# A change to a kernel

A Trainium2 kernel in raw Bass. Each change is traced through the code before it is run; then its result is given, and at the end why.

## The inputs

From the reference program:

~~~python
D_MODEL = 1024
BATCH = 1
SEQ = 256
DEPTH = 2
HEAD_DIM = 64
A_HEADS = 8
B_HEADS = 4
C_HEADS = 4
A_WIDTH = A_HEADS * HEAD_DIM
B_WIDTH = B_HEADS * HEAD_DIM
C_WIDTH = C_HEADS * HEAD_DIM
MIX_WIDTH = A_WIDTH + B_WIDTH + C_WIDTH
MOBA_BLOCK = 256
MOBA_TOPK = 3
MOBA_QCHUNK = 128
RET_CHUNK = 256
MLSTM_CHUNK = 128
PAD_MULT = 256
CONV_K = 4
RMS_EPS = 1e-6
HEAD_NORM_EPS = 1e-5
ROPE_BASE = 10000.0
SPLIT_SIZES = [A_WIDTH] * 4 + [B_WIDTH] * 4 + [C_WIDTH] * 5 + [C_HEADS, C_HEADS]
N_IN = sum(SPLIT_SIZES)
DEPTH_2 = 1
GRID_W = 64
D_MIX = D_MODEL
N_Q_HEADS = 8
N_KV_HEADS = 2
GQA_GROUP = N_Q_HEADS // N_KV_HEADS
ATTN_W = N_Q_HEADS * HEAD_DIM
KV_W = N_KV_HEADS * HEAD_DIM
LRU_W = D_MIX - ATTN_W
LRU_BLOCKS = 8
LRU_BW = LRU_W // LRU_BLOCKS
LRU_C = 8.0
CONV_W = 4
CONV_PAD_L = 2
ROPE_THETA = 10000.0
ROPE_HALF = HEAD_DIM // 2
Q_BLOCK = 128
N_EXPERTS = 32
TOP_K = 4
D_FF = D_MODEL
SWIGLU_ALPHA = 1.702
SWIGLU_LIMIT = 7.0
MOE_BLOCK = 256
NORM_EPS = 1e-5
def setup_inputs(seed=0):
    out = dict(first_inputs(seed))
    for name, value in second_inputs(seed + 1).items():
        if name != "x":
            out[name + "_2"] = value
    return out
def setup_inputs(seed=0):
    import zlib
    import numpy as np
    out = dict(_drawn_inputs(seed))
    spreads = {}
    factors = {'b_gate_2': 8.0, 'b_up_2': 24.172, 'b_down_2': 8.0}
    for name, (base, spread) in spreads.items():
        noise = np.random.default_rng([zlib.crc32(name.encode()), seed]).standard_normal(out[name].shape)
        drawn = base * np.exp(spread * noise) if base else spread * noise
        out[name] = __import__('jax').numpy.asarray(drawn.astype(out[name].dtype))
    for name, factor in factors.items():
        out[name] = (out[name] * factor).astype(out[name].dtype)
    return out
~~~

## The kernel

This version passes the check below. Parts that the changes do not touch are left out, as marked.

~~~python
from contextlib import ExitStack
import numpy as np
import concourse.bass as bass
from concourse import mybir
F32 = mybir.dt.float32
I32 = mybir.dt.int32
U32 = mybir.dt.uint32
ALU = mybir.AluOpType
ACT = mybir.ActivationFunctionType
AX = mybir.AxisListType.X
P = 128
D = 1024
S = 256
TC = S // P
KC = D // P
HD = 64
DEPTH = 2
A_HEADS, B_HEADS, C_HEADS = 8, 4, 4
# ... lines 19 to 21 left out
E = 32
TOPK = 4
T = 32
Q = P // T
QD = D // Q
# ... lines 27 to 31 left out
SCALE = HD ** -0.5
# ... lines 33 to 40 left out
TR_L, PJ_L, SC_L = 16, 18, 27
ARG_L, RES_L, POW_L = 8, 10, 4
OUT_L = 4
PJ_0, OUT_0 = 5, 2
# ... lines 45 to 49 left out
MAX_BLOCKS = 64
PACK_DOWNS, PACK_COUNT = 64, 512
TABLE = MAX_BLOCKS + S // T
# ... lines 53 to 67 left out
        at = inward // 2 if inward % 2 == 0 else pairs - 1 - inward // 2
# ... lines 69 to 71 left out
def shape_constants():
# ... lines 73 to 107 left out
    t["slot_iota"] = np.tile(np.arange(T, dtype=f), (P, Q))
    t["iota64"] = np.tile(np.arange(TABLE, dtype=f), (P, 1))
# ... lines 110 to 117 left out
    at, pos = {}, 0
    for k, v in t.items():
        at[k] = (pos, v.shape[1])
        pos += v.shape[1]
    return np.concatenate([v.astype(f) for v in t.values()], 1), at
def build(nc, ins, out):
    consts_at = ins["consts_at"]
    ctx = ExitStack()
    with ctx:
        def sb(name, shape, dt=F32):
            return ctx.enter_context(nc.sbuf_tensor(name, shape, dt))
        def sem(name):
            return ctx.enter_context(nc.semaphore(name))
# ... lines 131 to 136 left out
        const = sb("const", [P, ins["consts"].shape[1]])
        def K(name):
            a, n = consts_at[name]
            return const[:, a:a + n]
        ident, ones = K("ident"), K("ones")
# ... lines 142 to 144 left out
        xn = sb("xn", [P, TC, D])
        hT = before(1, 0, (KC, S))
# ... lines 147 to 151 left out
        roww = sb("roww", [P, D])
        qkw = sb("qkw", [P, 2, HD])
        brout = sb("brout", [P, E])
        small = sb("small", [P, 256])
        wr = sb("wr", [P, KC, E])
        mem1 = sb("mem1", [P, 8 * S])
# ... lines 158 to 162 left out
        vC = sb("vC", [P, TC, C_HEADS, HD + 1])
# ... lines 164 to 184 left out
        free_at = consts_at["swap"][0]
# ... lines 186 to 208 left out
        top_at = sb("top_at", [P, TC, 8], U32)
# ... lines 210 to 213 left out
        at = [0]
        def piece(*shape):
            n = int(np.prod(shape))
            a = mem2[:, at[0]:at[0] + n]
            at[0] += n
            return a if len(shape) == 1 else a.rearrange("p (c n) -> p c n", c=shape[0])
        logits, mask, expL, gates = (piece(TC, E) for _ in range(4))
        top, top_atf, place = piece(TC, 8), piece(TC, 8), piece(TC, E)
        negL, rsum = piece(TC), piece(TC)
        nblk, ncum, packed_high, packed_low = (piece(E) for _ in range(4))
        slot_at, slot_gate = piece(TC, TABLE), piece(TC, TABLE)
# ... lines 225 to 230 stand in the diff
        gates_down = const[2 * E:3 * E, free_at + D:free_at + D + S]
        xs_sb, xT, hT_sb, y_sb = (mem1[:, QD * i:QD * (i + 1)] for i in range(4))
        h_sb, g_sb = (mem1[0:2 * T, 512 * i:512 * (i + 1)] for i in (2, 3))
        hT_all = x_mem[:, SLOT:SLOT + HIDDEN * QD]
        u_sb, tanh_g = (const[0:2 * T, free_at + D + 512 * i:free_at + D + 512 * (i + 1)] for i in range(2))
# ... lines 236 to 242 stand in the diff
        spread, at_spot, earlier = (in_use[0:E, 128 + E * i:128 + E * (i + 1)] for i in range(3, 6))
        over_of = in_use[0:2 * E, 128 + 6 * E:128 + 6 * E + S // T]
        key_col, rank, spot = (in_use[0:2 * E, 128 + 6 * E + S // T + i:129 + 6 * E + S // T + i] for i in range(3))
        weight_slot = [ring[:, n, :] for n in range(8)] + [x_mem5[:, 0:SLOT]]
        assert len(weight_slot) == RING
# ... lines 248 to 254 stand in the diff
        x_in, consts_in = [sem(f"x_in{c}") for c in range(TC)], sem("consts_in")
        rows_in = sem("rows_in")
        ident_in = sem("ident_in")
        params_in, roww_in = sem("params_in"), sem("roww_in")
        w_in_slot = [sem(f"w_in_slot{i}") for i in range(SLOTS + 2)]
        expert_in = [sem(f"expert_in{i}") for i in range(RING)]
        half_used, down_used = sem("half_used"), sem("down_used")
        banks_clear = sem("banks_clear")
        load_begun = sem("load_begun")
        x_ready, xh_ready, sq_ready = sem("x_ready"), sem("xh_ready"), sem("sq_ready")
        xn_ready = sem("xn_ready")
        xw_ready = sem("xw_ready")
        tr_ready, tr_used = sem("tr_ready"), sem("tr_used")
        pj_ready, pj_used = sem("pj_ready"), sem("pj_used")
        sc_ready, sc_used = sem("sc_ready"), sem("sc_used")
        out_ready = sem("out_ready")
        act_arg, act_res = sem("act_arg"), sem("act_res")
        pow_arg, pow_res = sem("pow_arg"), sem("pow_res")
        probs_ready = sem("probs_ready")
        decay_ready, decay_squared = sem("decay_ready"), sem("decay_squared")
        qkC_ready, rotB_ready = sem("qkC_ready"), sem("rotB_ready")
        yC_ready, yB_ready = sem("yC_ready"), sem("yB_ready")
        fills = sem("fills")
        dve_step = sem("dve_step")
        xc_ready, lru_w_in, lru_w_zero = sem("xc_ready"), sem("lru_w_in"), sem("lru_w_zero")
        qk_ready, lru_ready, y2_ready = sem("qk_ready"), sem("lru_ready"), sem("y2_ready")
        bias_in, bdown_in, wr_in = sem("bias_in"), sem("bdown_in"), sem("wr_in")
        mask_ready, gates_ready, count_ready = sem("mask_ready"), sem("gates_ready"), sem("count_ready")
# ... lines 283 to 288 stand in the diff
               "selg", "gt", "gt_out", "bsel", "bias", "out", "weighted")}
        class Steps:
            def __init__(self, eng, s, base=0):
                self.eng, self.s, self.base, self.n = eng, s, base, 0
            def go(self, i):
                i.then_inc(self.s, 1)
                self.n += 1
            def wait(self):
                self.eng.wait_ge(self.s, self.base + self.n)
            def do(self, i):
                self.go(i)
                self.wait()
# ... lines 301 to 324 left out
        def _(sp):
            sp.dma_start(x[:, 0, :], ins["x"][0, 0:P, :]).then_inc(x_in[0], 16)
            sp.dma_start(const[:, 0:2 * P], ins["consts"][:, 0:2 * P]).then_inc(ident_in, 16)
            def load(slot, dst, src):
                sp.dma_start(dst, src).then_inc(w_in_slot[slot], 16)
# ... lines 330 to 332 left out
            def slot_free(turn, l):
                if turn >= SLOTS:
                    sp.wait_ge(pj_ready, l * PJ_L + (PJ_0 + 2 * (turn - SLOTS + 1)))
                elif turn in (3, 4):
                    sp.wait_ge(out_ready, l * OUT_L + (OUT_0 - 4 + turn))
                else:
                    sp.wait_ge(pj_ready, l * PJ_L + [1, 3, 5, 0, 0, 1][turn])
                sp.sem_inc(load_begun, 1)
            for l in range(DEPTH):
                w_in, w_out = ins["w_in"][l], ins["w_out"][l]
                for turn in range(LAYER_TURNS - 1):
# ... lines 344 to 348 left out
                    if l == 0 and turn == 2:
                        sp.dma_start(const[:, 2 * P:], ins["consts"][:, 2 * P:]).then_inc(consts_in, 16)
                    if l == 0 and turn == 3:
                        for dst, src in param_loads:
                            sp.dma_start(dst, src).then_inc(params_in, 16)
# ... lines 354 to 361 left out
            def load_turn(e, at, n):
                name, h = (GATE_UP_LOADS + DOWN_LOADS)[at]
                src = ins[name][0, e, 512 * h:512 * (h + 1), :]
                sp.dma_start(weight_slot[n % RING], src.rearrange("a (p c) n -> p (a c n)", p=P)).then_inc(expert_in[n % RING], 16)
# ... lines 366 to 371 left out
                return (e + 1, at) if at < 4 else (e, at)
            def free_before_experts(n):
                if n < 4:
                    sp.wait_ge(pj_ready, PJ_0 + DEPTH * PJ_L + [4, 4, 6, 16][n])
                elif n < 6:
                    sp.wait_ge(out_ready, OUT_0 + OUT_L * DEPTH + n)
# ... lines 378 to 384 stand in the diff
            for n in range(RING):
                free_before_experts(n)
                sp.sem_inc(load_begun, 1)
                e, at = load_of(n)
                load_turn(slice(e, e + 1), at, n)
            def reload(one, first_n, turns):
                through, expert = {}, {}
                for n in range(first_n, first_n + turns):
# ... lines 393 to 395 left out
                    if at < 2:
                        sp.wait_ge(half_used, through[e])
                    elif at < 4:
                        sp.wait_ge(ex["g"], through[e])
                    elif at == 4:
                        sp.wait_ge(down_used, through[e])
                    else:
                        sp.wait_ge(ex["y"], through[e] + 1)
                    sp.sem_inc(load_begun, 1)
# ... lines 405 to 414 left out
            sp.wait_ge(count_ready, 5)
# ... lines 416 to 419 left out
            for h in range(2):
                part = slice(512 * h, 512 * (h + 1))
                sp.wait_ge(xn_ready, 2 * DEPTH + 3 + h + 1)
                sp.dma_start(out[0, P:2 * P, part], xn[:, 1, part]).then_inc(out_done, 16)
            sp.wait_ge(out_done, 16 * 3)
        @block.gpsimd
        def _(pool):
            def load(dst, src, s):
                pool.dma_start(dst, src).then_inc(s, 16)
            pool.memset(vC[:, :, :, HD:HD + 1], 1.0).then_inc(fills, 1)
# ... lines 430 to 434 left out
            def power(at, n):
                pow_count[0] += 1
                pool.wait_ge(pow_arg, pow_count[0])
                pool.tensor_tensor(small[:, 32 + at:32 + at + n], small[:, at:at + n], minus_half[:, 0:n],
                                   ALU.pow).then_inc(pow_res, 1)
# ... lines 440 to 451 left out
            pool.wait_ge(x_ready, 2 * DEPTH + 4)
            load(roww[:, :], ins["norm2_g_2"][0].partition_broadcast(P), roww_in)
            power2(20)
            pool.wait_ge(y2_ready, 2)
            load(bias[0:E, :], ins["b_gate_2"][0], bias_in)
            load(bias[E:2 * E, :], ins["b_up_2"][0], bias_in)
# ... lines 458 to 463 stand in the diff
                at = pool.value_load(hid_at[0:1, bass.ds(j + 1, 1)], min_val=0, max_val=(HIDDEN - 1) * QD)
                pool.wait_ge(ex["ht_out"], j + 3)
                pool.wait_ge(ex["y"], j + 1)
                pool.tensor_copy(hT_sb, hT_all[:, bass.ds(at, QD)]).then_inc(ex["hs"], 1)
            pool.wait_ge(count_ready, 5)
# ... lines 469 to 473 left out
        def _(act):
# ... lines 475 to 484 left out
            for l in range(DEPTH):
# ... lines 486 to 502 left out
                for c in range(TC):
# ... lines 504 to 509 left out
                    half_square(x, c, 1, xn, 64).then_inc(sq_ready, 1)
# ... lines 511 to 569 left out
            for c in range(TC):
# ... lines 571 to 577 left out
                half_square(xn, c, 1, unread[1], 68).then_inc(sq_ready, 1)
# ... lines 579 to 585 left out
            A(lam(1), lam(0), ACT.Exp).then_inc(act_res, 1)
# ... lines 587 to 599 left out
            for d in range(2):
                for g in range(2):
                    for h in range(2):
                        b = unit2(6 + 4 * d + 2 * g + h)
                        for j in range(2):
                            c = 2 * h + j
                            i = A(gate[d][g][:, c, :], b[:, S * j:S * (j + 1)], ACT.Tanh, scale=0.5,
                                  bias=half_b[:, 8 * g + 4 * d + c:8 * g + 4 * d + c + 1])
# ... lines 608 to 613 left out
            def exponentials(pair):
                act.wait_ge(act_arg, DEPTH * ARG_L + SCORES_ARG[pair])
                for j in range(2):
                    for c in range(TC):
                        n = 2 * j + c
                        i = A(p2[:, 2 * (pair % 2) + j, S * c:S * (c + 1)], score_banks(pair)[j][:, S * c:S * (c + 1)], ACT.Exp,
                              scale=SCALE, bias=neg2[:, 4 * (pair % 2) + n:4 * (pair % 2) + n + 1],
                              accum_out=sum2[:, 4 * (pair % 2) + n:4 * (pair % 2) + n + 1])
                i.then_inc(act_res, 1)
            for d in range(2):
                arg2()
                A(decay2[d][:, :, :], gate[d][0][:, :, :], ACT.Exp).then_inc(decay_ready, 1)
# ... lines 626 to 634 left out
            decay_square(1)
            exponentials(3)
            for d in range(2):
                act.wait_ge(act_arg, DEPTH * ARG_L + ONE_MINUS_ARG[d])
                A(gate[d][0][:, :, :], gate[d][0][:, :, :], ACT.Sqrt, scale=-1.0).then_inc(act_res, 1)
            for n, (dst, src) in enumerate(((sqA, ao), (sqL, gate[0][0]))):
# ... lines 641 to 658 stand in the diff
            act.wait_ge(count_ready, 5)
            def turned_hidden(j, src=HTB):
                at = act.value_load(hid_at[0:1, bass.ds(j, 1)], min_val=0, max_val=(HIDDEN - 1) * QD)
# ... lines 662 to 669 stand in the diff
                act.wait_ge(ex["ht"], j + 1)
                A(xT, XTB, ACT.Copy).then_inc(ex["xt_out"], 1)
                turned_hidden(j)
                act.wait_ge(ex["gc"], j + 1)
                A(tanh_g, g_sb, ACT.Tanh, scale=SWIGLU_ALPHA / 2).then_inc(ex["eg"], 1)
            blocks = act.value_load(n_total[0:1, 0:1], min_val=E, max_val=MAX_BLOCKS - 1)
# ... lines 676 to 678 left out
            unread = ring[:, 0, 0:2 * D].rearrange("p (n d) -> p n d", n=4)
# ... lines 680 to 686 left out
            act.wait_ge(pow_res, DEPTH * POW_L + 6)
# ... lines 688 to 692 left out
            act.dma_start(out[0, 0:P, :], xn[:, 0, :]).then_inc(out_done, 16)
        @block.tensor
        def _(pe):
            mm = nc.tensor.matmul
# ... lines 697 to 711 left out
            def causal_scores(b, stationary, moving, r):
                mm(b[:, 0:S], stationary[r:r + HD, 0:P], moving[r:r + HD, :], start=True, stop=True)
                return mm(b[:, S:CAUSAL], stationary[r:r + HD, P:S], moving[r:r + HD, P:S], start=True, stop=True,
                          skip_group_check=True)
            pe.sem_inc(pj_ready, PJ_0)
            pe.sem_inc(out_ready, OUT_0)
# ... lines 718 to 720 left out
            tp(TR[1][:, 0:n], rows[0:n, :], ident[0:n, 0:n]).then_inc(tr_ready, 1)
            def turn_chunk(banks, c):
                for n in range(2):
# ... lines 724 to 726 left out
                    i.then_inc(tr_ready, 1)
            for l in range(DEPTH):
# ... lines 729 to 732 left out
                def tr(u):
                    pe.wait_ge(tr_used, l * TR_L + max(u, 1))
# ... lines 735 to 757 left out
                def a_turn(pair):
                    pe.wait_ge(probs_ready, l * 4 + (pair + 1))
                    for h in (2 * pair, 2 * pair + 1):
# ... lines 761 to 763 left out
                        i.then_inc(tr_ready, 1)
                def a_out(pair):
                    b = sc([14, 17, 24, 25][pair])
                    pe.wait_ge(tr_used, l * TR_L + [9, 11, 13, 16][pair])
# ... lines 768 to 774 left out
                pe.wait_ge(xn_ready, 2 * l + 1)
                turn_chunk(tr, 0)
                pe.wait_ge(tr_used, l * TR_L + 3)
# ... lines 778 to 781 left out
                pe.wait_ge(xn_ready, 2 * l + 2)
                turn_chunk(tr, 1)
                project(pj(0), w, 0, n, range(4, KC)).then_inc(pj_ready, 1)
                pe.wait_ge(tr_used, l * TR_L + 5)
# ... lines 786 to 820 left out
                for c in range(TC):
                    b = sc(8 + c)
                    for h in range(C_HEADS):
                        o = b[:, (HD + 1) * h:(HD + 1) * (h + 1)]
                        lhs = [wC[:, h, 0:P]] if c == 0 else [wC[:, h, P:S], wC[:, h, S:CAUSAL]]
                        for s, w in enumerate(lhs):
                            i = mm(o, w, vC[:, s, h, :], start=(s == 0), stop=(s == len(lhs) - 1),
                                   skip_group_check=True)
# ... lines 829 to 841 left out
                for c in range(2):
                    b = sc(18 + c)
                    for j in range(2):
                        i = mm(b[:, S * j:S * (j + 1)], K("swap"), rawB[:, 2 * c + j, :], start=True, stop=True,
                               skip_group_check=True)
# ... lines 847 to 873 left out
                for c in range(TC):
                    for h in range(B_HEADS):
                        o = b[:, 256 * c + HD * h:256 * c + HD * (h + 1)]
                        lhs = [sB[:, h, 0:P]] if c == 0 else [sB[:, h, P:S], sB[:, h, S:CAUSAL]]
                        for s, w in enumerate(lhs):
                            i = mm(o, w, vgB[:, s, HD * h:HD * (h + 1)], start=(s == 0), stop=(s == len(lhs) - 1),
                                   skip_group_check=True)
# ... lines 881 to 904 left out
            tr_n = [2 + DEPTH * TR_L]
            def tr2(u=0):
                pe.wait_ge(tr_used, tr_n[0] - 1)
                tr_n[0] += 1
                return TR[tr_n[0] % 2]
# ... lines 910 to 921 left out
            pe.wait_ge(xn_ready, 2 * DEPTH + 1)
            turn_chunk(tr2, 0)
            pe.wait_ge(tr_used, tr_n[0])
# ... lines 925 to 928 left out
            pe.wait_ge(xn_ready, 2 * DEPTH + 2)
            turn_chunk(tr2, 1)
            project(pj2(0), w, 0, n, range(4, KC)).then_inc(pj_ready, 1)
            pe.wait_ge(tr_used, tr_n[0])
# ... lines 933 to 957 left out
            for chunks in ((4,), (0, 1), (2, 3)):
# ... lines 959 to 962 left out
                i.then_inc(tr_ready, 1)
            pe.wait_ge(tr_used, tr_n[0])
# ... lines 965 to 967 left out
            def turn2(pair):
                pe.wait_ge(probs_ready, DEPTH * 4 + pair + 1)
                for j in range(2):
# ... lines 971 to 975 left out
                    i.then_inc(tr_ready, 1)
            def out2(pair):
                pe.wait_ge(tr_used, tr_n[0])
# ... lines 979 to 984 left out
                i.then_inc(tr_ready, 1)
            w = [slot_cols(4, 512), slot_cols(5, 512)]
            def attn_rows(ks, first, chunks=range(TC)):
                pe.wait_ge(y2_ready, 1 if first else 2)
# ... lines 989 to 1009 left out
            attn_rows((1, 3), False).then_inc(out_ready, 1)
            def lru_rows(n):
# ... lines 1012 to 1014 left out
                i.then_inc(out_ready, 1)
            sums = tr2()
            assert sums is LB[3]
            def square_sums(s, sq):
                pe.wait_ge(act_res, DEPTH * RES_L + SQUARE_RES[s])
                for c in range(TC):
                    for k in range(LC):
                        i = mm(sums[:, 2 * s + c:2 * s + c + 1], sq[:, k, P * c:P * (c + 1)], ones[:, 0:1], start=(k == 0),
                               stop=(k == LC - 1), skip_group_check=True)
                return i
            square_sums(0, sqA)
            pe.wait_ge(lru_ready, 1)
            lru_rows(0)
            square_sums(1, sqL).then_inc(tr_ready, 1)
            lru_rows(1)
# ... lines 1030 to 1036 stand in the diff
            def pairs_of(a):
                return a.rearrange("s (p c) -> s p c", c=2)
            def gather(dst):
                for c in range(TC):
                    for q in range(Q):
                        i = mm(pairs_of(dst[quarter[q], 0:QD]), sel[:, c, :], contracted(xn[:, c, :], q), start=(c == 0),
                               stop=(c == TC - 1), skip_group_check=True)
                return i
# ... lines 1045 to 1066 left out
            def biases():
                for q in range(Q):
                    of = slice(E * (q // 2), E * (q // 2 + 1))
                    i = mm(gate_up_bank(q), bsel[of, :], bias[of, 512 * (q % 2):512 * (q % 2 + 1)], start=True, stop=False,
                           skip_group_check=True)
                i.then_inc(ex["bias"], 1)
            def add_up(turn):
                for q in range(Q):
                    c = (q + turn) % 2
                    half = slice(QD * (q % 2), QD * (q % 2 + 1))
                    i = mm(OUT[2 * c + q // 2][:, half], gT[quarter[q], P * c:P * (c + 1)], y_sb[quarter[q], :],
                           start=False, stop=False, skip_group_check=True)
                return i
            def turn_rows(c):
                pe.wait_ge(x_ready, 2 * DEPTH + 5 + c)
                for n in range(2):
                    if c:
# ... lines 1084 to 1109 stand in the diff
            before = K("tri")
            counts, totals = PJ[0], PJ[1]
            mm(counts[:, 0:E], before, mask[:, 0, :], start=True, stop=True)
            mm(counts[:, E:2 * E], ones, mask[:, 0, :], start=True, stop=False, skip_group_check=True)
            mm(counts[:, E:2 * E], before, mask[:, 1, :], start=False, stop=True, skip_group_check=True).then_inc(out_ready, 1)
            mm(totals[:, 0:E], ones, mask[:, 0, :], start=True, stop=False, skip_group_check=True)
            mm(totals[:, 0:E], ones, mask[:, 1, :], start=False, stop=True, skip_group_check=True)
            for m in range(2):
                for c in range(TC):
# ... lines 1119 to 1131 stand in the diff
            pe.wait_ge(ex["xs_out"], 1)
            turn_tokens2(UB, xs_sb).then_inc(ex["xt"], 1)
            pe.wait_ge(first_ready, 1)
            pe.wait_ge(earlier_ready, 1)
            b = tr2()
            for m in range(2):
                i = mm(b[E * m:E * (m + 1), 0:1], earlier, blocks_of[0:E, :], start=True, stop=True, skip_group_check=True)
            i.then_inc(tr_ready, 1)
            b = tr2()
# ... lines 1141 to 1144 left out
            mm(b[0:1, S + E:S + 2 * E], K("expert_no")[0:E, :], at_spot, start=True, stop=True,
               skip_group_check=True).then_inc(tr_ready, 1)
# ... lines 1147 to 1151 left out
            b = tr2()
            for n, src in enumerate((placeT, gatesT)):
                for c in range(TC):
                    o = TABLE * (2 * n + c)
                    i = mm(b[:, o:o + TABLE], src[:, P * c:P * (c + 1)], of_expert[0:E, :], start=True, stop=True,
                           skip_group_check=True)
            i.then_inc(tr_ready, 1)
# ... lines 1159 to 1165 stand in the diff
                return i
            def gate_up(downs, j, weights):
                pe.wait_ge(ex["xt_out"], j + 1)
                gate_up_product(weights(0), weights(1), 0, range(4)).then_inc(half_used, 1)
                pe.wait_ge(ex["sel"], j + 2)
                pe.wait_ge(ex["gt_out"], downs + 1)
                gather(XGB).then_inc(ex["xs"], 1)
                gate_up_product(weights(2), weights(3), 1, range(4)).then_inc(ex["g"], 1)
                pe.wait_ge(ex["y_out"], downs + 1)
                pe.wait_ge(ex["xs_out"], j + 2)
# ... lines 1176 to 1182 left out
                pe.sem_inc(banks_clear, 1)
                biases()
            def down(last, j, weights):
                pe.wait_ge(ex["selg"], j * TC + TC)
                pe.wait_ge(ex["xs_out"], last + 1)
                pe.wait_ge(ex["gt_out"], j + 1)
# ... lines 1189 to 1191 left out
                pe.wait_ge(ex["y_out"], j + 1)
                pe.sem_inc(banks_clear, 1)
# ... lines 1194 to 1206 left out
            def gate_up_then_down(e, one, at, rounds):
# ... lines 1208 to 1212 left out
                first = before_e + downs
# ... lines 1214 to 1229 left out
            pe.sem_inc(banks_clear, 1)
# ... lines 1231 to 1242 left out
            pe.wait_ge(ex["bias"], blocks + 1)
# ... lines 1244 to 1246 left out
            pe.sem_inc(banks_clear, 1)
# ... lines 1248 to 1250 left out
            pe.wait_ge(ex["y_out"], blocks + 1)
            pe.wait_ge(ex["gt_out"], blocks + 1)
# ... lines 1253 to 1256 left out
        def _(v):
            tt, ts, stt = v.tensor_tensor, v.tensor_scalar, v.scalar_tensor_tensor
            def bc(a, n):
                return a.unsqueeze(2).to_broadcast([a.shape[0], a.shape[1], n])
            for c in range(TC):
                v.wait_ge(x_in[c], 16)
                v.sem_inc(x_ready, 1)
            st = Steps(v, dve_step)
            n_sq, n_pow, n_tr = [0], [0], [1]
            def powered(i):
                i.then_inc(pow_arg, 1)
                n_pow[0] += 1
                v.wait_ge(pow_res, n_pow[0])
            def tr2():
                n_tr[0] += 1
                v.wait_ge(tr_ready, n_tr[0])
                return TR[n_tr[0] % 2]
            def tr2_done(i):
                i.then_inc(tr_used, 1)
            def mean_square(c):
                n_sq[0] += 1
                v.wait_ge(sq_ready, n_sq[0])
                stt(out=small[:, c:c + 1], in0=small[:, 64 + 2 * c:65 + 2 * c], scalar=RMS_EPS,
                    in1=small[:, 65 + 2 * c:66 + 2 * c], op0=ALU.add, op1=ALU.add).then_inc(pow_arg, 1)
            def normalised(c):
                n_pow[0] += 1
                v.wait_ge(pow_res, n_pow[0])
# ... lines 1284 to 1300 left out
            for l in range(DEPTH):
# ... lines 1302 to 1393 left out
                tri = K("tri").unsqueeze(1).unsqueeze(1).to_broadcast([P, C_HEADS, 2, P])
# ... lines 1395 to 1613 left out
            v.wait_ge(pow_res, n_pow[0])
# ... lines 1615 to 1646 left out
            def weighted(src, key, chunks, first, ready):
                for n, c in enumerate(chunks):
                    i = ts(yT[:, first + c, :], src[:, c, :], col(key, c), None, ALU.mult)
                    i.then_inc(ready, 1) if n == len(chunks) - 1 else st.go(i)
            def maxima2(pair):
# ... lines 1652 to 1656 left out
                st.wait()
# ... lines 1658 to 1688 left out
            v.wait_ge(tr_used, n_tr[0])
# ... lines 1690 to 1705 left out
            v.sem_inc(tr_used, 1)
# ... lines 1707 to 1711 left out
            st.wait()
# ... lines 1713 to 1718 left out
            v.sem_inc(tr_used, 1)
            def add_rows(bank, n, at, last=False):
                c, part = n // 2, slice(512 * (n % 2), 512 * (n % 2 + 1))
                i = stt(out=x[:, c, part], in0=bank[:, :], scalar=small[:, at + c:at + c + 1], in1=x[:, c, part], op0=ALU.mult,
                        op1=ALU.add)
                i.then_inc(x_ready, 1) if last else st.go(i)
            for c in range(TC):
                for n in (2 * c, 2 * c + 1):
                    v.wait_ge(out_ready, OUT_0 + OUT_L * DEPTH + 1)
                    add_rows(PJ[n], n, 32)
                st.wait()
                for n in (2 * c, 2 * c + 1):
                    v.wait_ge(out_ready, OUT_0 + OUT_L * DEPTH + 2 + n)
# ... lines 1732 to 1767 stand in the diff
            st.wait()
            arg2(ts(negL.unsqueeze(2), top[:, :, 0:1], -1.0, None, ALU.mult))
            for c in range(TC):
# ... lines 1771 to 1786 stand in the diff
            st.go(v.tensor_reduce(rsum, gates, AX, ALU.add))
# ... lines 1788 to 1798 stand in the diff
            st.do(v.tensor_copy(mine, PJ[1][0:2 * E, E:E + 1]))
            st.go(ts(lower, key_row, key_col, None, ALU.is_lt))
            st.do(ts(over_of, K("filled")[0:2 * E, :], mine, None, ALU.is_lt))
            st.go(v.tensor_reduce(rank, lower, AX, ALU.add))
            v.tensor_reduce(blocks_of, over_of, AX, ALU.add).then_inc(first_ready, 1)
            st.wait()
            blocks = K("iota64")
            st.do(stt(out=spot_terms, in0=blocks[0:2 * E, 0:E], scalar=rank, in1=K("spot_of_rank")[0:2 * E, :], op0=ALU.is_equal,
                      op1=ALU.mult))
# ... lines 1808 to 1813 stand in the diff
            ts(earlier, b[0:E, 0:E], spot[0:E, :], None, ALU.is_gt).then_inc(earlier_ready, 1)
            v.wait_ge(earlier_ready, 1)
            v.sem_inc(tr_used, 1)
            v.wait_ge(first_ready, 1)
            b = tr2()
# ... lines 1819 to 1825 stand in the diff
            b = tr2()
            st.do(ts(placeT, b[0:E, 0:S], slot_0[0:E, :], None, ALU.add))
            stt(out=of_expert, in0=blocks[0:2 * E, :], scalar=block_1, in1=of_expert, op0=ALU.is_lt, op1=ALU.mult).then_inc(tables_ready, 1)
            v.tensor_copy(n_blocks[0:1, :], b[0:1, S:S + E]).then_inc(counts_0, 1)
            v.tensor_copy(expert_at[0:1, :], b[0:1, S + E:S + 2 * E]).then_inc(count_ready, 1)
            st.go(v.tensor_copy(nblk[0:1, :], b[0:1, S:S + E]))
            st.wait()
            v.wait_ge(count_ready, 2)
            v.wait_ge(counts_0, 1)
            v.sem_inc(tr_used, 1)
            st.go(v.tensor_tensor_scan(ncum[0:1, :], ones[0:1, 0:E], nblk[0:1, :], 0.0, ALU.mult, ALU.add))
            b = tr2()
# ... lines 1838 to 1844 stand in the diff
            v.tensor_copy(n_through[:, :], ncum).then_inc(count_ready, 1)
            st.go(ts(packed_high[:, 1:E], nblk[:, 1:E], float(PACK_COUNT), -float(PACK_COUNT + PACK_DOWNS), ALU.mult, ALU.add))
# ... lines 1847 to 1860 stand in the diff
            chunked = lambda a: a.rearrange("q (c p) -> q p c", c=4)
            natural = lambda a: a.rearrange("q (p c) -> q p c", c=4)
# ... lines 1863 to 1868 stand in the diff
                v.wait_ge(half_used, j + 1)
                of = of_expert[0:2 * E, bass.ds(j + 1, 1)].to_broadcast([2 * E, T])
                v.tensor_copy(bsel, of).then_inc(ex["bsel"], 1)
                v.wait_ge(ex["g"], j + 1)
                ts(g_sb, GB[0:2 * T, :], SWIGLU_LIMIT, None, ALU.min).then_inc(ex["gc"], 1)
                v.wait_ge(ex["uc"], j + 1)
                st2.do(ts(u_sb, u_sb, SWIGLU_LIMIT, -SWIGLU_LIMIT, ALU.min, ALU.max))
                v.wait_ge(ex["gc"], j + 1)
                st2.do(stt(out=u_sb, in0=u_sb, scalar=1.0, in1=g_sb, op0=ALU.add, op1=ALU.mult))
# ... lines 1878 to 1882 left out
            def down(j):
                v.wait_ge(ex["gt"], j + 1)
                v.wait_ge(ex["added"], j + 1)
                v.tensor_copy(gT, XGB[:, 0:S]).then_inc(ex["gt_out"], 1)
# ... lines 1887 to 1891 left out
                v.tensor_copy(y_sb, YB[:, 0:QD]).then_inc(ex["y_out"], 1)
# ... lines 1893 to 1898 left out
            with v.Fori(1, E) as e:
                before_e = number(n_first, bass.ds(e - 1, 1), 0, MAX_BLOCKS - 2)
                downs = number(n_blocks, bass.ds(e - 1, 1), 1, S // T)
                first = number(n_first, bass.ds(e, 1), 0, MAX_BLOCKS - 2)
# ... lines 1903 to 1907 left out
            first = number(n_first, slice(E - 1, E), 0, MAX_BLOCKS - 2)
# ... lines 1909 to 1911 left out
            v.wait_ge(roww_in, 48)
            v.wait_ge(ex["out"], 1)
            for n in (2, 3, 0, 1):
# ... lines 1915 to 1917 left out
                tt(xn[:, c, part], OUT[n][:, :], roww[:, part], ALU.mult).then_inc(ex["weighted"], 1)
# ... lines 1919 to 1922 left out
            for h in range(2):
                part = slice(512 * h, 512 * (h + 1))
                ts(xn[:, 1, part], xn[:, 1, part], small[:, 33:34], None, ALU.mult).then_inc(xn_ready, 1)
# ... lines 1926 to 1929 left out
def kernel(**inputs):
# ... lines 1931 to 1934 left out
    tables, where = shape_constants()
# ... lines 1936 to 1944 left out
~~~

## The check

Each version is built for the chip and then run in the instruction-level simulator with its race detector on. The run must end, and the outputs must be finite and agree with the reference within bounds. A version can fail by a data race, a semaphore race, a deadlock, NaN or inf, wrong values, a read of memory that it has not written, or a refusal by the build. The simulator fills memory that was never written with NaN and refuses most reads of bytes that still belong to an earlier tile.

## Change 1, to the kernel above

~~~diff
--- before.py
+++ after.py
@@ -225,6 +225,12 @@
         of_expert = piece(TABLE)[0:2 * E, :]
         blocks_of, block_0, block_1, slot_0, mine = (piece(1)[0:2 * E, :] for _ in range(5))
         n_total = sb("n_total", [P, 1], I32)
+        in_use = vC[:, :, :, :].rearrange("p c h d -> p (c h d)")
+        quarter = [slice(T * q, T * (q + 1)) for q in range(Q)]
+        stacked = piece(E)
+        w2q = const[:, free_at + 2 * D + S:free_at + 2 * D + 2 * S]
+        logitsT = mem1[:, 6 * QD:7 * QD]
+        same = in_use[:, 128:128 + TC * TOPK * E].rearrange("p (c k e) -> p c k e", c=TC, k=TOPK)
         gatesT = mem4[0:E, D:D + S]
         placeT = mem4[0:E, D + S:D + 2 * S]
         bias, bdown = const[0:2 * E, free_at:free_at + D], const[2 * E:3 * E, free_at:free_at + D]
@@ -236,7 +242,6 @@
         flat = lambda a: a[:, :, :].rearrange("p c n -> p (c n)")
         selg = flat(cg)[:, 0:TC * P].rearrange("p (c n) -> p c n", c=TC)
         gT = flat(cg)[:, TC * P:TC * P + S]
-        in_use = vC[:, :, :, :].rearrange("p c h d -> p (c h d)")
         sel = in_use[:, 0:TC * T].rearrange("p (c n) -> p c n", c=TC)
         bsel = in_use[0:2 * E, TC * T:TC * T + T]
         lower, spot_terms, key_row = (in_use[0:2 * E, 128 + E * i:128 + E * (i + 1)] for i in range(3))
@@ -248,7 +253,7 @@
         bank = [ctx.enter_context(nc.psum_tensor(f"bank{i}", [P, 512], F32)) for i in range(8)]
         PJ, TR, SC = bank[0:4], bank[4:6], bank[6:8]
         LB = [bank[6], bank[7], bank[5], bank[4]]
-        OUT = [bank[2], bank[3], bank[6], bank[7]]
+        OUT = [bank[6], bank[7], bank[2], bank[3]]
         GB, UB, YB, XGB = bank[0], bank[1], bank[4], bank[5]
         HTB, XTB = YB[:, 0:QD], YB[:, QD:2 * QD]
         LAST_HTB = GB[:, 0:QD]
@@ -283,6 +288,8 @@
         tables_ready, first_ready = sem("tables_ready"), sem("first_ready")
         x_used, bias_added, counts_0 = sem("x_used"), sem("bias_added"), sem("counts_0")
         spread_ready, at_spot_ready, earlier_ready = sem("spread_ready"), sem("at_spot_ready"), sem("earlier_ready")
+        rows0_turned, hT0_ready, w2q_ready, stacked_ready = (sem(n) for n in ("rows0_turned", "hT0_ready", "w2q_ready", "stacked_ready"))
+        logitsT_ready, logitsT_out, exp_ready, zeroed = (sem(n) for n in ("logitsT_ready", "logitsT_out", "exp_ready", "zeroed"))
         out_done = sem("out_done")
         ex = {n: sem("ex_" + n) for n in
               ("sel", "xs", "xs_out", "xt", "xt_out", "g", "uc", "gc", "eg", "h", "ht", "ht_out", "hs", "y", "y_out", "sum", "added",
@@ -378,7 +385,7 @@
                 elif n == 6:
                     sp.wait_ge(x_ready, 2 * DEPTH + 6)
                 elif n == 7:
-                    sp.wait_ge(out_ready, OUT_0 + OUT_L * DEPTH + 7)
+                    sp.wait_ge(logitsT_ready, 2)
                 else:
                     sp.wait_ge(xn_ready, 2 * DEPTH + 3)
                     sp.wait_ge(x_used, 1)
@@ -458,6 +465,9 @@
             load(bdown[:, :], ins["b_down_2"][0], bdown_in)
             power2(4)
             power2(2)
+            pool.memset(y_sb, 0.0).then_inc(zeroed, 1)
+            pool.memset(gT, 0.0).then_inc(zeroed, 1)
+            pool.memset(h_sb, 0.0).then_inc(zeroed, 1)
             pool.wait_ge(xn_ready, 2 * DEPTH + 3)
             load(roww[:, :], ins["final_g_2"].partition_broadcast(P), roww_in)
             def next_hidden(j):
@@ -641,18 +651,27 @@
                 act.wait_ge(act_arg, DEPTH * ARG_L + 11 + n)
                 A(dst[:, :, :], src[:, :, :], ACT.Square).then_inc(act_res, 1)
             n_arg[0] = DEPTH * ARG_L + 12
+            act.wait_ge(roww_in, 32)
+            for q in range(Q):
+                w2 = roww[quarter[q], :].rearrange("k (h p b c) -> k h b p c", h=2, b=2, c=2)[:, q // 2, q % 2, :, :]
+                A(w2q[quarter[q], :].rearrange("k (p c) -> k p c", c=2), w2, ACT.Copy).then_inc(w2q_ready, 1)
             for c in range(TC):
                 act.wait_ge(x_ready, 2 * DEPTH + 5 + c)
                 i = A(xn[:, c, :], x[:, c, :], ACT.Square, accum_out=small[:, 64 + c:65 + c])
                 i.then_inc(act_res, 1)
+                if c == 0:
+                    act.wait_ge(rows0_turned, 1)
+                    A(hT[:, 0:4, 0:P], PJ[0][:, :].rearrange("p (k s) -> p k s", k=4), ACT.Copy).then_inc(hT0_ready, 1)
+            A(expL[:, 0, 0:1], ones[:, 0:1], ACT.Exp).then_inc(exp_ready, 1)
+            act.wait_ge(pow_res, DEPTH * POW_L + 5)
+            for c in range(TC):
+                i = A(xn[:, c, :], x[:, c, :], ACT.Copy, scale=small[:, 32 + c:33 + c])
+            i.then_inc(xn_ready, 1)
+            act.wait_ge(exp_ready, 1)
             arg2()
             for c in range(TC):
                 i = A(expL[:, c, :], logits[:, c, :], ACT.Exp, bias=negL[:, c:c + 1])
             i.then_inc(act_res, 1)
-            act.wait_ge(ex["xs"], 1)
-            by_chunk = lambda a: a.rearrange("q (p c) -> q c p", c=2)
-            as_chunks = lambda a: a.rearrange("q (c p) -> q c p", c=2)
-            A(as_chunks(xs_sb), by_chunk(GB[:, 0:QD]), ACT.Copy).then_inc(ex["xs_out"], 1)
             act.sem_inc(ex["ht_out"], 1)
             act.wait_ge(ex["xt"], 1)
             A(xT, UB[:, 0:QD], ACT.Copy).then_inc(ex["xt_out"], 1)
@@ -662,8 +681,6 @@
                 act.wait_ge(ex["ht"], j + 1)
                 A(hT_all[:, bass.ds(at, QD)], src, ACT.Copy).then_inc(ex["ht_out"], 1)
             def gate_up(j):
-                act.wait_ge(ex["xs"], j + 2)
-                A(as_chunks(xs_sb), by_chunk(XGB[:, 0:QD]), ACT.Copy).then_inc(ex["xs_out"], 1)
                 act.wait_ge(ex["g"], j + 1)
                 act.wait_ge(ex["h"], j + 1)
                 A(u_sb, UB[2 * T:4 * T, :], ACT.Copy).then_inc(ex["uc"], 1)
@@ -1030,7 +1047,6 @@
             lru_rows(2)
             pe.wait_ge(tr_used, tr_n[0])
             lru_rows(3)
-            quarter = [slice(T * q, T * (q + 1)) for q in range(Q)]
             cols_of = [slice(QD * q, QD * (q + 1)) for q in range(Q)]
             def contracted(a, q):
                 return a.rearrange("k (h p b c) -> k h b p c", h=2, b=2, c=2)[:, q // 2, q % 2, :, :]
@@ -1084,26 +1100,37 @@
                         b = tr2()
                     else:
                         b = PJ[n]
-                        tr_n[0] += 1
+                        tr_n[0] += n
                     for k in range(4):
                         i = tp(b[:, P * k:P * (k + 1)], x[:, c, P * (4 * n + k):P * (4 * n + k + 1)], ident)
-                    i.then_inc(tr_ready, 1)
+                    i.then_inc(tr_ready if (c, n) != (0, 0) else rows0_turned, 1)
             def route(c):
                 for k in range(KC):
-                    i = mm(PJ[c][:, 0:E], hT[:, k, P * c:P * (c + 1)], wr[:, k, :], start=(k == 0), stop=(k == KC - 1))
-                i.then_inc(out_ready, 1)
+                    i = mm(PJ[c][quarter[k % 4], 0:P], wr[:, k, :], hT[:, k, P * c:P * (c + 1)], start=(k < 4), stop=(k >= 4),
+                           skip_group_check=True)
+                i.then_inc(logitsT_ready, 1)
+            def turn_logits(c):
+                at = 2 * P + E * c
+                mm(PJ[0][:, at:at + E], logitsT[:, P * c:P * (c + 1)], stacked, start=True, stop=True,
+                   skip_group_check=True).then_inc(out_ready, 1)
             def begin_sums(n):
                 c, h = n // 2, n % 2
                 return mm(OUT[n][:, :], ident, x[:, c, 512 * h:512 * (h + 1)], start=True, stop=False, skip_group_check=True)
             turn_rows(0)
             first_turned = tr_n[0]
+            begin_sums(0)
             turn_rows(1)
             pe.wait_ge(wr_in, 16)
+            pe.wait_ge(hT0_ready, 1)
             pe.wait_ge(tr_used, first_turned)
             route(0)
             pe.wait_ge(tr_used, tr_n[0])
             route(1)
-            for n in range(4):
+            pe.wait_ge(stacked_ready, 1)
+            for c in range(TC):
+                pe.wait_ge(logitsT_out, c + 1)
+                turn_logits(c)
+            for n in range(1, 4):
                 i = begin_sums(n)
             i.then_inc(x_used, 1)
             pe.wait_ge(mask_ready, 1)
@@ -1119,13 +1146,14 @@
                     i = mm(totals[E * m:E * (m + 1), E:E + 1], mask[:, c, :], ones[:, 0:1], start=(c == 0),
                            stop=(c == TC - 1), skip_group_check=True)
             i.then_inc(out_ready, 1)
+            pe.wait_ge(xn_ready, 2 * DEPTH + 3)
+            pe.wait_ge(ex["sel"], 1)
+            gather(GB).then_inc(ex["xs"], 1)
             pe.wait_ge(gates_ready, 1)
             b = tr2()
             for c in range(TC):
                 i = tp(b[0:E, P * c:P * (c + 1)], gates[:, c, :], ident)
             i.then_inc(tr_ready, 1)
-            pe.wait_ge(ex["sel"], 1)
-            gather(GB).then_inc(ex["xs"], 1)
             pe.wait_ge(spread_ready, 1)
             b = tr2()
             mm(b[0:2 * E, 0:E], ones[0:E, 0:2 * E], spread, start=True, stop=True).then_inc(tr_ready, 1)
@@ -1159,7 +1187,7 @@
             pe.sem_inc(ex["y"], 1)
             pe.wait_ge(counts_0, 1)
             expert_0 = pe.value_load(n_blocks[0:1, 0:1], min_val=1, max_val=S // T)
-            pe.wait_ge(tr_used, tr_n[0])
+            pe.wait_ge(zeroed, 3)
             def turn_hidden(dst=HTB):
                 for c in range(4):
                     i = tp(dst[:, 2 * T * c:2 * T * (c + 1)], h_sb[:, P * c:P * (c + 1)], ident[0:2 * T, 0:2 * T])
@@ -1732,36 +1760,36 @@
                     add_rows(LB[n], n, 34, last=n % 2)
             v.wait_ge(x_ready, 2 * DEPTH + 6)
             iota = K("slot_iota")
-            def select(at0, at1, ready):
-                st2.go(ts(sel[:, 0, :], iota[:, 0:T], at0, None, ALU.is_equal))
-                ts(sel[:, 1, :], iota[:, 0:T], at1, None, ALU.is_equal).then_inc(ready, 1)
-            for c in range(TC):
-                for n in range(2):
-                    b = tr2() if c else PJ[n]
-                    if c == 0:
-                        n_tr[0] += 1
-                        v.wait_ge(tr_ready, n_tr[0])
-                    tr2_done(v.tensor_copy(hT[:, 4 * n:4 * n + 4, P * c:P * (c + 1)], b[:, :].rearrange("p (k s) -> p k s", k=4)))
+            by_chunk = lambda a: a.rearrange("q (p c) -> q c p", c=2)
+            as_chunks = lambda a: a.rearrange("q (c p) -> q c p", c=2)
+            def select(at0, at1, ready, of=K("slot_iota")[:, 0:T]):
+                st2.go(ts(sel[:, 0, :], of, at0, None, ALU.is_equal))
+                ts(sel[:, 1, :], of, at1, None, ALU.is_equal).then_inc(ready, 1)
+            def turned_rows(c, n):
+                b = tr2()
+                if c == 0:
+                    b = PJ[n]
+                tr2_done(v.tensor_copy(hT[:, 4 * n:4 * n + 4, P * c:P * (c + 1)], b[:, :].rearrange("p (k s) -> p k s", k=4)))
+            turned_rows(0, 1)
+            turned_rows(1, 0)
             act_done(14)
             ts(small[:, 0:2], small[:, 64:66], 1.0 / D, NORM_EPS, ALU.mult, ALU.add).then_inc(pow_arg, 1)
-            st.go(v.memset(y_sb, 0.0))
-            st.go(v.memset(h_sb, 0.0))
-            st.go(v.memset(gT, 0.0))
-            st.go(tt(K("tri"), K("tri"), ident, ALU.subtract))
+            turned_rows(1, 1)
+            v.tensor_reduce(stacked, ident.rearrange("p (q e) -> p e q", q=Q), AX, ALU.add).then_inc(stacked_ready, 1)
             tt(bsel[:, :], ident[0:2 * E, 0:1].to_broadcast([2 * E, T]), ident[0:2 * E, E:E + 1].to_broadcast([2 * E, T]),
                ALU.add).then_inc(ex["bsel"], 1)
+            v.wait_ge(logitsT_ready, 1)
+            v.tensor_copy(logitsT[:, 0:P], PJ[0][:, 0:P]).then_inc(logitsT_out, 1)
+            st.go(tt(K("tri"), K("tri"), ident, ALU.subtract))
+            v.wait_ge(logitsT_ready, 2)
+            v.tensor_copy(logitsT[:, P:2 * P], PJ[1][:, 0:P]).then_inc(logitsT_out, 1)
             v.tensor_copy(hid_at[:, :], K("hid_at")).then_inc(count_ready, 1)
             n_pow[0] += 1
             v.wait_ge(pow_res, n_pow[0])
-            v.wait_ge(roww_in, 32)
-            for c in range(TC):
-                i = stt(out=xn[:, c, :], in0=x[:, c, :], scalar=small[:, 32 + c:33 + c], in1=roww[:, :], op0=ALU.mult,
-                        op1=ALU.mult)
-                i.then_inc(xn_ready, 1) if c else st.go(i)
-            for c in range(TC):
-                v.wait_ge(out_ready, OUT_0 + OUT_L * DEPTH + 6 + c)
-                st.go(stt(out=logits[:, c, :], in0=PJ[c][:, 0:E], scalar=small[:, 32 + c:33 + c], in1=brout[:, :],
-                          op0=ALU.mult, op1=ALU.add))
+            v.wait_ge(out_ready, OUT_0 + OUT_L * DEPTH + 7)
+            for c in range(TC):
+                st.go(stt(out=logits[:, c, :], in0=PJ[0][:, 2 * P + E * c:2 * P + E * (c + 1)], scalar=small[:, 32 + c:33 + c],
+                          in1=brout[:, :], op0=ALU.mult, op1=ALU.add))
             st.wait()
             for c in range(TC):
                 st.go(v.max(out=top[:, c, :], in_=logits[:, c, :]))
@@ -1771,16 +1799,9 @@
                 st.go(v.max_index(top_at[:, c, :], top[:, c, :], logits[:, c, :]))
             st.wait()
             st.do(v.tensor_copy(top_atf, top_at[:, :, :]))
-            for k in range(TOPK):
-                for c in range(TC):
-                    at = top_atf[:, c, k:k + 1]
-                    if k == 0:
-                        i = ts(mask[:, c, :], K("iota64")[:, 0:E], at, None, ALU.is_equal)
-                    else:
-                        i = stt(out=mask[:, c, :], in0=K("iota64")[:, 0:E], scalar=at, in1=mask[:, c, :], op0=ALU.is_equal, op1=ALU.add)
-                    i.then_inc(mask_ready, 1) if (k, c) == (TOPK - 1, TC - 1) else st.go(i)
-                if k < TOPK - 1:
-                    st.wait()
+            st.do(tt(same, K("iota64")[:, 0:E].unsqueeze(1).unsqueeze(1).to_broadcast([P, TC, TOPK, E]),
+                     top_atf[:, :, 0:TOPK].unsqueeze(3).to_broadcast([P, TC, TOPK, E]), ALU.is_equal))
+            v.tensor_reduce(mask, same.rearrange("p c k e -> p c e k"), AX, ALU.add).then_inc(mask_ready, 1)
             act_done(15)
             v.wait_ge(mask_ready, 1)
             st.do(tt(gates, expL, mask, ALU.mult))
@@ -1788,11 +1809,10 @@
             v.wait_ge(out_ready, OUT_0 + OUT_L * DEPTH + 8)
             st.do(stt(out=place, in0=PJ[0][:, 0:2 * E].rearrange("p (c e) -> p c e", c=2), scalar=1.0, in1=mask,
                       op0=ALU.add, op1=ALU.mult))
-            st.go(v.reciprocal(rsum, rsum))
-            st.do(ts(place, place, -1.0, None, ALU.add))
+            st2 = st
+            select(place[:, 0, 0:1], place[:, 1, 0:1], ex["sel"], of=K("iota64")[:, 1:T + 1])
+            st.do(v.reciprocal(rsum, rsum))
             tt(gates, gates, bc(rsum, E), ALU.mult).then_inc(gates_ready, 1)
-            st2 = st
-            select(place[:, 0, 0:1], place[:, 1, 0:1], ex["sel"])
             v.wait_ge(out_ready, OUT_0 + OUT_L * DEPTH + 9)
             st.go(tt(key_row, PJ[1][0:2 * E, 0:E], K("key_row")[0:2 * E, :], ALU.add))
             st.go(tt(key_col, PJ[1][0:2 * E, E:E + 1], K("key_col")[0:2 * E, :], ALU.add))
@@ -1808,6 +1828,9 @@
             st.do(v.tensor_reduce(spot, spot_terms, AX, ALU.add))
             ts(spread, ident[0:E, 0:E], spot[0:E, :], None, ALU.mult).then_inc(spread_ready, 1)
             ts(at_spot, blocks[0:E, 0:E], spot[0:E, :], None, ALU.is_equal).then_inc(at_spot_ready, 1)
+            v.wait_ge(w2q_ready, 4)
+            v.wait_ge(ex["xs"], 1)
+            tt(as_chunks(xs_sb), by_chunk(GB[:, 0:QD]), by_chunk(w2q), ALU.mult).then_inc(ex["xs_out"], 1)
             b = tr2()
             tr2_done(v.tensor_copy(gatesT, b[0:E, 0:S]))
             b = tr2()
@@ -1819,7 +1842,7 @@
             first = b[0:2 * E, 0:1]
             st.go(v.tensor_copy(block_0, first))
             st.go(tt(block_1, blocks_of, first, ALU.add))
-            tr2_done(ts(slot_0, first, float(T), None, ALU.mult))
+            tr2_done(ts(slot_0, first, float(T), -1.0, ALU.mult, ALU.add))
             st.wait()
             v.wait_ge(tr_used, n_tr[0])
             st.go(ts(of_expert, blocks[0:2 * E, :], block_0, None, ALU.is_ge))
@@ -1838,7 +1861,11 @@
             tables = b[:, 0:4 * TABLE].rearrange("p (n c j) -> p n c j", n=2, c=TC)
             st.do(stt(out=slot_at, in0=blocks.unsqueeze(1).to_broadcast([P, TC, TABLE]), scalar=-float(T),
                       in1=tables[:, 0, :, :], op0=ALU.mult, op1=ALU.add))
-            v.wait_ge(ex["xs"], 1)
+            tr2_done(ts(slot_gate, tables[:, 1, :, :], 0.5, None, ALU.mult))
+            v.wait_ge(tr_used, n_tr[0])
+            v.sem_inc(ex["gt_out"], 1)
+            v.sem_inc(ex["y_out"], 1)
+            v.sem_inc(ex["h"], 1)
             select(slot_at[:, 0, 1:2], slot_at[:, 1, 1:2], ex["sel"])
             tt(n_first[:, :], ncum, nblk, ALU.subtract).then_inc(count_ready, 1)
             v.tensor_copy(n_total[:, :], ncum[:, E - 1:E]).then_inc(count_ready, 1)
@@ -1847,14 +1874,9 @@
             st.do(stt(out=packed_low[:, 1:E], in0=nblk[:, 0:E - 1], scalar=float(PACK_DOWNS - 1), in1=ncum[:, 0:E - 1],
                       op0=ALU.mult, op1=ALU.add))
             tt(packed[:, 1:E], packed_high[:, 1:E], packed_low[:, 1:E], ALU.add).then_inc(count_ready, 1)
-            tr2_done(ts(slot_gate, tables[:, 1, :, :], 0.5, None, ALU.mult))
             st.go(v.tensor_copy(gates_down, gatesT))
             st.wait()
-            v.wait_ge(tr_used, n_tr[0])
             v.wait_ge(count_ready, 5)
-            v.sem_inc(ex["gt_out"], 1)
-            v.sem_inc(ex["y_out"], 1)
-            v.sem_inc(ex["h"], 1)
             for c in range(TC):
                 ts(selg[:, c, :], iota, slot_at[:, c, 0:1], slot_gate[:, c, 0:1], ALU.is_equal, ALU.mult).then_inc(ex["selg"], 1)
             st_main = st.base + st.n
@@ -1863,6 +1885,8 @@
             def gate_up(j, step):
                 st2 = Steps(v, dve_step, step)
                 v.wait_ge(ex["xs"], j + 2)
+                v.wait_ge(ex["bias"], j + 1)
+                tt(as_chunks(xs_sb), by_chunk(XGB[:, 0:QD]), by_chunk(w2q), ALU.mult).then_inc(ex["xs_out"], 1)
                 for c in range(TC):
                     i = ts(sel[:, c, :], iota[:, 0:T], slot_at[:, c, bass.ds(j + 2, 1)], None, ALU.is_equal)
                     i.then_inc(ex["sel"], 1) if c else st2.go(i)
~~~

### Trace

1. Hunks in order.
   - Names: `stacked` (mem2 piece), `w2q` (const tail), `logitsT` (mem1 1536:1792) and `same` (in_use 128:384) are new. `OUT` becomes banks 6, 7, 2, 3. Eight semaphores are added.
   - SP: slot 7 waits `logitsT_ready` 2.
   - Pool: it clears y_sb, gT and h_sb.
   - ACT: it fills w2q, copies PJ[0] into hT, runs a dummy Exp and writes xn. The xs copies leave ACT.
   - PE: `tr_n` loses one step and `begin_sums(0)` moves up. Routing is transposed over four quadrants, the first gather moves up, and a `tr_used` wait becomes `zeroed` 3.
   - DVE: new turns, logits, mask, 1-based place, xs products, and earlier `gt_out`, `y_out`, `h`.

2. Do the turn counters still agree? Let both stand at N. PE in `turn_rows(0)` adds n, so 0 then 1, reaching N+1; the n=0 group increments `rows0_turned` instead of `tr_ready`. `turn_rows(1)` reaches N+3. DVE calls `tr2()` for (0,1), (1,0) and (1,1), also three. Both sides lose one, so `TR[n % 2]` flips on both together. The second turn of c=1 waits `tr_used` N+1, which `turned_rows(0,1)` gives without needing anything later. The counts agree.

3. PJ[0] goes to hT through ACT: `wait_ge(rows0_turned, 1)`, then the copy with `hT0_ready`. `route(0)` waits `hT0_ready` 1 and `first_turned` = N+1, covering both halves of chunk 0. `route(1)` waits N+3. ACT reads bank 0 while PE writes bank 1 or 6, so no bank is shared.

4. Does `begin_sums(0)` hit a bank in use? It runs after `x_ready` 2*DEPTH+5, once DVE has finished chunk 0: PJ[0], PJ[1], LB[0]=bank 6, LB[1]=bank 7. OUT[0] is now bank 6. DVE is then on banks 2, 3, 5 and 4 for chunk 1. The old OUT[0], bank 2, would have collided; the reorder fits. Banks 7, 2 and 3 start after `turn_rows(1)` waited for +6.

5. Routing: k=0..3 start quadrants 0..3 and k=4..7 add to the same ones. The Trainium skill (PSUM page) says `first_mm` clears only the written quadrants of the bank, so no start erases another quadrant's sum. Shapes are wr [128,32] and hT [128,128] into [32,128]. `stacked[p,e]` is 1 where p mod 32 = e, so `turn_logits` sums the four quadrants into [128,32] at columns 256 and 288. Its second start clears bits but not the data of the first. DVE has copied PJ[0][:,0:128] before `logitsT_out` 1, so PE writes no bank being read.

6. `out_ready`: `turn_logits` gives +6 and +7, and counts and totals give +8 and +9. DVE waits 7, 8 and 9. SP's slot 7 wait on `logitsT_ready` 2 still follows the last PE read of hT.

7. Is xn safe on ACT? ACT's Squares increment `act_res`, DVE's `act_done(14)` precedes the `pow_arg` increment, and the Pool result is waited by ACT as `DEPTH * POW_L + 5`. The final norm waits 6, so 5 is the preceding power. The copy writes x times the scale and gives the same single `xn_ready` increment. Slot 8, which takes x, still waits for that and for `x_used`. Pool's last roww load follows `xn_ready`, which stands behind the w2q copies on ACT's FIFO queue. The dummy Exp has its own wait before the real Exp rewrites expL.

8. Is the norm gain applied to matching columns? `gather` puts column (h,p,b,c) with h=q//2, b=q%2 into quarter q at 2p+c. w2q uses the same rearrangement of the broadcast row. Both factors go through `by_chunk`, and the output through `as_chunks`. One input is PSUM, the other SBUF, which is legal. DVE waits `w2q_ready` 4, one per quarter.

9. The early gather writes GB=bank 0, which held the counts. It waits `ex["sel"]` 1, given only after `st.do(stt(out=place...` has read bank 0. Totals stay in bank 1 until DVE copies `mine`, before the xs product. `turn_tokens2(UB)` waits `xs_out` 1, so that bank is free too. PE needs no later DVE step to give `xs` 1, so no cycle forms.

10. Place is now count+1, or 0 when unmasked. Comparing with iota64[1:33] matches ranks 0..31. `slot_0` becomes 32*first-1: rank 0 gives 32*first, and an unmasked token gives 32*first-1, as before. `st2 = st` precedes `select`. Values are unchanged.

11. Mask: `same` is [P,2,4,32] with three free dims on each operand, and the reduce sums k into [P,2,32]. It overlaps `lower`, `spread` and their neighbours, but DVE waits `mask_ready` before those are written. `sel` at 0:64 and `bsel` at 64:96 lie below 128.

12. Pool clears: `power2(2)` takes the `pow_arg` that DVE posts after `out_ready` +5 and `act_done(14)`, so the printed mixer reads precede it. y_sb is 768:1024 and h_sb 1024:1536; logitsT at 1536 touches neither. PE waits `zeroed` 3, and DVE rewrites these tiles only after later PE signals. g_sb overlaps logitsT but is written only in the expert loop.

13. Does the lost `tr_used` wait expose TR banks? DVE now waits `tr_used` n_tr and then posts `gt_out`, `y_out` and `h`. `gather(XGB)` on bank 5 waits `gt_out`, and the step after it waits `y_out`. Lines 1214 to 1229 are left out; no printed bank 4 or 5 write escapes.

14. Does the loop deadlock? For j=0 DVE waits `xs` 2 and `bias` 1. The closing `wait_ge(ex["bias"], blocks + 1)` implies one bias group before the first block, so `bias` 1 does not depend on `xs_out` 2. For j=5 it waits `xs` 7 and `bias` 6; PE gives `bias` 7 after `xs_out` 7. The last block has the same spacing. Rewriting xs_sb after `xs` j+2 follows PE's turn of the previous rows, since matmuls complete in order. `down` waits `xs_out` before reusing XGB. ACT's dropped `xs` wait is implied by its `g` wait.

15. Who owns w2q's bytes? They start at free_at+2D+S; u_sb and tanh_g end at free_at+2D. The table layout and the size of mem2 are left out, so neither total can be formed; nothing printed overlaps.

16. Forecast: no printed line gives a fault. The riskiest new access is the early gather into bank 0, closed by `wait_ge(ex["sel"], 1)` behind the completed place read. The remaining doubt is the w2q region and the hidden lines. The version is expected to pass.

Verdict before the run: it passes the check (chance of passing: 80 in 100).

### Result

The version passed the check. It also gave the right result on a Trainium2 chip.

## Why change 1 passed

A near version failed with a data race:

~~~text
PsumBankConflict: PSUM bank conflict (core 0): PE WRITE(bank2) and the earlier DVE READ(bank2) both use PSUM bank 2, partitions 0-31, and nothing orders them: the earlier instruction is DVE instruction #475 and engine PE is only synchronized with DVE instructions through #474.
[cut]
~~~

From that version to this one (the hunks that bear on the fault; 3 others are left out):

~~~diff
--- before.py
+++ after.py
@@ -254,5 +254,5 @@
         PJ, TR, SC = bank[0:4], bank[4:6], bank[6:8]
         LB = [bank[6], bank[7], bank[5], bank[4]]
-        OUT = [bank[2], bank[3], bank[6], bank[7]]
+        OUT = [bank[6], bank[7], bank[2], bank[3]]
         GB, UB, YB, XGB = bank[0], bank[1], bank[4], bank[5]
         HTB, XTB = YB[:, 0:QD], YB[:, QD:2 * QD]
@@ -1114,11 +1114,10 @@
                 mm(PJ[0][:, at:at + E], logitsT[:, P * c:P * (c + 1)], stacked, start=True, stop=True,
                    skip_group_check=True).then_inc(out_ready, 1)
-            def begin_sums(n, h):
-                c, at = n // 2, 512 * (n % 2) + QD * h
-                return mm(OUT[n][:, QD * h:QD * (h + 1)], ident, x[:, c, at:at + QD], start=True, stop=False, skip_group_check=True)
+            def begin_sums(n):
+                c, h = n // 2, n % 2
+                return mm(OUT[n][:, :], ident, x[:, c, 512 * h:512 * (h + 1)], start=True, stop=False, skip_group_check=True)
             turn_rows(0)
             first_turned = tr_n[0]
-            begin_sums(0, 0)
-            begin_sums(0, 1)
+            begin_sums(0)
             turn_rows(1)
             pe.wait_ge(wr_in, 16)
~~~

`begin_sums(0)` could most easily have broken. It follows `turn_rows(0)`, which waits only for `x_ready` 2 * DEPTH + 5, so PE is ordered behind DVE's chunk 0 alone: PJ[0], PJ[1], LB[0] (bank 6) and LB[1] (bank 7). DVE may still be in chunk 1, reading PJ[2] (bank 2), PJ[3] (bank 3), LB[2] (bank 5) and LB[3] (bank 4). `OUT = [bank[6], bank[7], bank[2], bank[3]]` sends the early write to bank 6, already read. The other three sums follow `turn_rows(1)`, which waits for +6.

The near version issued `begin_sums(0, 0)` at the same point with OUT[0] = bank 2. Its message names a PE write and a DVE read of bank 2, with PE synchronized only through #474. The read #475 is likely the first chunk 1 `add_rows(PJ[n], n, 32)`, at n = 2. Splitting the sums into halves does not cause this; the bank and the early call do.

The rule is in the message and the skill's PSUM page: two engines on one bank and quadrant must be ordered. Before the change, all sums began after both `turn_rows` calls and both `route` calls, which protected bank 2 there.

The trace in hindsight. Step 4 decided it: it named the wait +5, the banks DVE still reads, and "The old OUT[0], bank 2, would have collided". One false statement is in step 3: "PE writes bank 1 or 6". Before its `hT0_ready` wait PE also runs `turn_rows(1)` into the TR banks, 4 and 5; none is bank 0, so its close stands. Steps 13, 14 and 15 rested partly on left-out lines: the bank 4 and 5 writes, the first bias group and the size of the const tail. Step 12's claim for gT covers printed reads only. The pass settles these for the simulator, and the chip result was right.

To carry over. When an accumulation is started earlier, list which PSUM banks the other engine has finished reading at exactly the semaphore value waited for, and check the target bank against that list.
